# A change to a kernel

A Trainium2 kernel in raw Bass. Each change is traced through the code before it is run; then its result is given, and at the end why.

## The inputs

From the reference program:

~~~python
D_MODEL = 1024
BATCH = 1
SEQ = 1024
DEPTH = 1
MEM_LEN = 256
EPS = 1e-6
SB_HEADS = 16
SB_HEAD_DIM = 64
SB_WIDTH = SB_HEADS * SB_HEAD_DIM
SB_BLOCK = 128
SSD_EXPAND = 2
SSD_INNER = SSD_EXPAND * D_MODEL
SSD_HEAD_DIM = 64
SSD_HEADS = SSD_INNER // SSD_HEAD_DIM
SSD_GROUPS = 4
SSD_HEADS_PER_GROUP = SSD_HEADS // SSD_GROUPS
SSD_STATE = 128
SSD_CONV = 4
SSD_CHUNK = 128
SSD_CONV_DIM = SSD_INNER + 2 * SSD_GROUPS * SSD_STATE
MEM_HEADS = 4
MEM_HEAD_DIM = 256
MEM_WIDTH = MEM_HEADS * MEM_HEAD_DIM
N_BRANCHES = 3
D_FF = 4 * D_MODEL
IN_SIZES = (3 * SB_WIDTH, SSD_INNER, SSD_CONV_DIM, SSD_HEADS, MEM_WIDTH, N_BRANCHES * D_MODEL)
D_IN_PROJ = int(sum(IN_SIZES))
SPLIT_POINTS = tuple(int(v) for v in np.cumsum(IN_SIZES)[:-1])
kernel_name = "hybrid_gated_stickbreak_ssd_memxattn_block"
_drawn_inputs = setup_inputs
def setup_inputs(seed: int = 0) -> dict:
    key = jax.random.key(seed)
    ks = jax.random.split(key, 24)
    nrm = jax.random.normal
    f32 = jnp.float32
    def gain(k, n):
        return 1.0 + 0.05 * nrm(k, (DEPTH, n), f32)
    dt0 = jnp.exp(jax.random.uniform(ks[6], (DEPTH, SSD_HEADS), f32, minval=np.log(1e-3), maxval=np.log(1e-1)))
    dt_bias = dt0 + jnp.log(-jnp.expm1(-dt0))
    return {
        "x": nrm(ks[0], (BATCH, SEQ, D_MODEL), f32),
        "mem": nrm(ks[1], (BATCH, MEM_LEN, D_MODEL), f32),
        "norm_mix_pre": gain(ks[2], D_MODEL),
        "w_in": nrm(ks[3], (DEPTH, D_MODEL, D_IN_PROJ), f32) * D_MODEL ** -0.5,
        "conv_w": nrm(ks[4], (DEPTH, SSD_CONV, SSD_CONV_DIM), f32) * SSD_CONV ** -0.5,
        "conv_b": 0.02 * nrm(ks[5], (DEPTH, SSD_CONV_DIM), f32),
        "dt_bias": dt_bias,
        "a_log": jnp.log(jax.random.uniform(ks[7], (DEPTH, SSD_HEADS), f32, minval=1.0, maxval=16.0)),
        "d_skip": 1.0 + 0.1 * nrm(ks[8], (DEPTH, SSD_HEADS), f32),
        "ssd_norm": gain(ks[9], SSD_INNER),
        "norm_mem": gain(ks[10], D_MODEL),
        "w_mem_kv": nrm(ks[11], (DEPTH, D_MODEL, 2 * MEM_WIDTH), f32) * D_MODEL ** -0.5,
        "w_sb_out": nrm(ks[12], (DEPTH, SB_WIDTH, D_MODEL), f32) * SB_WIDTH ** -0.5,
        "w_ssd_out": nrm(ks[13], (DEPTH, SSD_INNER, D_MODEL), f32) * SSD_INNER ** -0.5,
        "w_mem_out": nrm(ks[14], (DEPTH, MEM_WIDTH, D_MODEL), f32) * MEM_WIDTH ** -0.5,
        "w_o": nrm(ks[15], (DEPTH, D_MODEL, D_MODEL), f32) * D_MODEL ** -0.5,
        "norm_mix_post": gain(ks[16], D_MODEL),
        "norm_mlp_pre": gain(ks[17], D_MODEL),
        "w_up": nrm(ks[18], (DEPTH, D_MODEL, D_FF), f32) * D_MODEL ** -0.5,
        "w_down": nrm(ks[19], (DEPTH, D_FF, D_MODEL), f32) * D_FF ** -0.5,
        "norm_mlp_post": gain(ks[20], D_MODEL),
    }
def setup_inputs(seed=0):
    import zlib
    import numpy as np
    out = dict(_drawn_inputs(seed))
    spreads = {}
    factors = {'conv_b': 16.615, 'norm_mem': 8.0, 'd_skip': 7.632, 'ssd_norm': 8.0}
    for name, (base, spread) in spreads.items():
        noise = np.random.default_rng([zlib.crc32(name.encode()), seed]).standard_normal(out[name].shape)
        drawn = base * np.exp(spread * noise) if base else spread * noise
        out[name] = __import__('jax').numpy.asarray(drawn.astype(out[name].dtype))
    for name, factor in factors.items():
        out[name] = (out[name] * factor).astype(out[name].dtype)
    return out
~~~

## The kernel

This version passes the check below. Parts that the changes do not touch are left out, as marked.

~~~python
from contextlib import ExitStack, contextmanager
import concourse.bass as bass
from concourse import mybir
F32 = mybir.dt.float32
F32R = mybir.dt.float32r
ALU = mybir.AluOpType
ACT = mybir.ActivationFunctionType
AX_X = mybir.AxisListType.X
P = 128
D = 1024
KB = D // P
S = 1024
TB = S // P
# ... lines 14 to 16 left out
EPS = 1e-6
# ... lines 18 to 30 left out
def split3(hi, lo):
    (ah, bh), (al, bl) = hi, lo
    return ((ah, bh), (ah, bl), (al, bh))
def norm_to_feature_major(nc, name, src, tokens, gain, xh, xl, consts):
    n_pairs = tokens // P // 2
    with stage(nc) as ctx:
# ... lines 37 to 43 stand in the diff
        gains = sb("gain", [P, KB])
        turned = ctx.enter_context(nc.psum_tensor(f"{name}_ps", [P, 2, D], F32))
        gain_loaded = sem("gain_loaded")
        loaded = [sem(f"loaded{s}") for s in range(2)]
# ... lines 48 to 51 left out
        hi_done = [sem(f"hi{s}") for s in range(2)]
# ... lines 53 to 55 left out
        def _(sp):
            sp.dma_start(gains[:], gain).then_inc(gain_loaded, 16)
            with sp.Fori(0, n_pairs) as i:
                for s in range(2):
                    sp.wait_ge(normed[s], i)
                    sp.dma_start(x_tile[:, s], src[bass.ds(i * 256 + s * P, P), :]).then_inc(loaded[s], 16)
        @block.scalar
        def _(act):
            with act.Fori(0, n_pairs) as i:
                for s in range(2):
                    act.wait_ge(loaded[s], i * 16 + 16)
# ... lines 67 to 70 left out
                    nc.scalar.activation(root[:, s:s + 1], sums[:, s:s + 1], ACT.Sqrt, scale=1.0 / D,
                                         bias=consts["eps"][:]).then_inc(rooted, 1)
# ... lines 73 to 79 left out
        def _(dve):
            dve.wait_ge(gain_loaded, 16)
            with dve.Fori(0, n_pairs) as i:
                for s in range(2):
# ... lines 84 to 87 left out
                    nc.vector.tensor_scalar(u[:, s], x_tile[:, s], rstd[:, s:s + 1], None,
                                            ALU.mult).then_inc(normed[s], 1)
                for s in range(2):
                    dve.wait_ge(turned_done[s], i + 1)
                    dve.wait_ge(lo_done[s], i)
                    nc.vector.tensor_tensor(
                        scaled[:, s].rearrange("p (k t) -> p k t", k=KB),
                        turned[:, s].rearrange("p (k t) -> p k t", k=KB),
                        gains[:, :, None].broadcast_to([P, KB, P]), ALU.mult).then_inc(gained[s], 1)
                for s in range(2):
                    dve.wait_ge(hi_done[s], i + 1)
                    dve.wait_ge(gained[s], i + 1)
                    hi = xh[:, :, bass.ds(i * 256 + s * P, P)].bitcast(F32)
                    nc.vector.tensor_tensor(xl[:, :, bass.ds(i * 256 + s * P, P)],
                                            scaled[:, s].rearrange("p (k t) -> p k t", k=KB), hi,
                                            ALU.subtract).then_inc(lo_done[s], 1)
        @block.tensor
        def _(pe):
            with pe.Fori(0, n_pairs) as i:
                for s in range(2):
                    pe.wait_ge(normed[s], i + 1)
                    pe.wait_ge(gained[s], i)
                    for k in range(KB):
                        last = nc.tensor.transpose(turned[:, s, k * P:(k + 1) * P], u[:, s, k * P:(k + 1) * P],
# ... lines 112 to 122 stand in the diff
    sp.wait_ge(ring.split[s], i)
    sp.dma_start(ring.raw[:, s], w[bass.ds(row, 1)].rearrange("a p n -> (a p) n")).then_inc(ring.loaded[s], 16)
def split_weights(nc, pool, ring, i, s):
# ... lines 126 to 132 stand in the diff
def product(nc, ring, s, xh, xl, out, tokens):
    n = min(tokens, HALF)
    for h in range(tokens // n):
        for k in range(KB):
            for j, (w, x) in enumerate(split3((ring.hi, xh), (ring.lo, xl))):
                last = nc.tensor.matmul(out[:, h * n:(h + 1) * n], w[:, s, k], x[:, k, h * n:(h + 1) * n],
                                        start=(k == 0 and j == 0), stop=(k == KB - 1 and j == 2))
    return last
def input_projection(nc, w_in, w_dt, conv_w, conv_b, proj, dt_bias, a_log, dt_out, da_out, xh, xl, consts):
    with stage(nc) as ctx:
# ... lines 143 to 150 stand in the diff
        conv = sb("conv", [P, 2, S])
        cw, cb = sb("cw", [P, n_conv, CONV]), sb("cb", [P, n_conv])
        wd, wdh, wdl = sb("wd", [P, KB, 32]), sb("wdh", [P, KB, 32], F32R), sb("wdl", [P, KB, 32], F32R)
        bias_row, a_row = sb("bias", [P, 32]), sb("a", [P, 32])
        raw, capped, soft = (sb(n, [P, TB, 32]) for n in ("dtraw", "dtcap", "dtsoft"))
# ... lines 156 to 159 left out
        evacuated = [sem(f"evac{s}") for s in range(2)]
        stored = [sem(f"stored{s}") for s in range(2)]
# ... lines 162 to 166 left out
        def _(sp):
# ... lines 168 to 171 left out
            with sp.Fori(0, N_IN // 2 - 1) as i:
                for s in range(2):
                    load_weights(sp, ring, w_in, i + 1, s, i * 2 + s + 2)
                    sp.wait_ge(evacuated[s], i + 1)
                    sp.dma_start(proj[bass.ds(i * 2 + s, 1)].rearrange("a p n -> (a p) n"),
                                 out_tile[:, s]).then_inc(stored[s], 16)
            for s in range(2):
                sp.wait_ge(evacuated[s], N_IN // 2)
                sp.dma_start(proj[N_IN - 2 + s], out_tile[:, s]).then_inc(stored[s], 16)
# ... lines 181 to 232 left out
        def _(dve):
# ... lines 234 to 236 left out
            nc.vector.tensor_tensor(raw[:], ps_dt[:], bias_row[:, None, :].broadcast_to([P, TB, 32]),
                                    ALU.add).then_inc(dt_dve, 1)
            dve.wait_ge(dt_dve, 1)
            nc.vector.tensor_scalar(capped[:], raw[:], 40.0, None, ALU.min).then_inc(dt_dve, 1)
            dve.wait_ge(dt_act, 3)
            nc.vector.tensor_tensor(dt_out[:], soft[:], raw[:], ALU.max).then_inc(dt_dve, 1)
            nc.vector.tensor_scalar(a_row[:], a_row[:], -1.0, None, ALU.mult).then_inc(dt_dve, 1)
            dve.wait_ge(dt_dve, 4)
            nc.vector.tensor_tensor(da_out[:], dt_out[:], a_row[:, None, :].broadcast_to([P, TB, 32]),
                                    ALU.mult).then_inc(dt_dve, 1)
            with dve.Fori(0, n_conv // 2) as j:
                for s in range(2):
                    dve.wait_ge(padded_done[s], j + 1)
                    dve.wait_ge(evacuated[s], j + X0 // 2)
                    c = j * 2 + s
                    nc.vector.tensor_scalar(conv[:, s], padded[:, s, 0:S], cw[:, bass.ds(c, 1), 0],
                                            cb[:, bass.ds(c, 1)], ALU.mult, ALU.add).then_inc(conv_step[s], 1)
                    for tap in range(1, CONV):
                        dve.wait_ge(conv_step[s], j * CONV + tap)
                        nc.vector.scalar_tensor_tensor(
                            conv[:, s], padded[:, s, tap:tap + S], cw[:, bass.ds(c, 1), tap], conv[:, s],
                            ALU.mult, ALU.add).then_inc(conv_step[s], 1)
def stick_breaking(nc, proj, y, consts):
    with stage(nc) as ctx:
# ... lines 261 to 267 stand in the diff
        beta, keep = sb("beta", [P, 2, S]), sb("keep", [P, 2, S])
        rest = sb("rest", [P, 2, S + 1])
        w = sb("w", [P, 2, S])
# ... lines 271 to 275 left out
        loaded, v_loaded, qk_hi, qk_split = (sem(n) for n in ("ld", "vld", "qkhi", "qksplit"))
        ones_set = sem("ones")
        scores, beta_done, masked, keep_done, scanned, weighted = (
            sem(n) for n in ("scores", "beta", "masked", "keep", "scanned", "weighted"))
        turned, hi_done, lo_done = sem("turned"), sem("hi"), sem("lo")
        y_done, y_out, stored = sem("ydone"), sem("yout"), sem("stored")
# ... lines 282 to 290 left out
        def _(sp):
            with sp.Fori(0, SB_PAIRS) as p:
                sp.wait_ge(qk_split, p * 2)
                for n, b in enumerate((Q0, K0)):
                    sp.dma_start(qkv[:, n], proj[bass.ds(p + b, 1)].rearrange("a p n -> (a p) n")
                                 ).then_inc(loaded, 16)
                sp.wait_ge(turned, p * U)
                sp.dma_start(qkv[:, 2], proj[bass.ds(p + V0, 1)].rearrange("a p n -> (a p) n")
# ... lines 299 to 361 left out
        def _(act):
            with act.Fori(0, SB_PAIRS) as p:
                def hi(u):
# ... lines 365 to 375 left out
                for i in range(N + LAG):
# ... lines 377 to 385 left out
                    while u < U and units[u][1] == n:
                        hi(u)
                        u += 1
                    if n % 4 == 3:
# ... lines 390 to 392 left out
                        if g == 0:
                            act.wait_ge(stored, p * 16)
# ... lines 395 to 397 left out
        def _(pool):
            with pool.Fori(0, SB_PAIRS) as p:
                def weigh(n):
# ... lines 401 to 404 left out
                    nc.gpsimd.tensor_tensor(w[:, n % 2, 0:cols], beta[:, n % 2, 0:cols],
                                            rest[:, n % 2, S - cols + 1:S + 1], ALU.mult).then_inc(weighted, 1)
                for i in range(N):
# ... lines 408 to 415 stand in the diff
        @block.vector
        def _(dve):
            nc.vector.memset(rest[:, :, S:S + 1], 1.0).then_inc(ones_set, 1)
            dve.wait_ge(ones_set, 1)
            with dve.Fori(0, SB_PAIRS) as p:
                def lo(u):
                    dve.wait_ge(hi_done, p * U + u + 1)
                    out, src = moved(u, wtl, vl)
                    hi = moved(u, wth, vh)[0].bitcast(F32)
                    nc.vector.tensor_tensor(out, src, hi, ALU.subtract).then_inc(lo_done, 1)
                dve.wait_ge(loaded, p * 32 + 32)
# ... lines 427 to 436 left out
                for i in range(N + LAG):
                    if i < N:
                        t = steps[i][1]
                        cols = (t + 1) * P
                        dve.wait_ge(masked, p * N + i + 1)
                        nc.vector.tensor_scalar(keep[:, i % 2, 0:cols], beta[:, i % 2, 0:cols], -1.0, 1.0,
                                                ALU.mult, ALU.add).then_inc(keep_done, 1)
# ... lines 444 to 446 left out
                        nc.vector.tensor_tensor_scan(rest[:, i % 2, S - cols:S][:, ::-1], down, down, 1.0,
                                                     ALU.mult, ALU.bypass).then_inc(scanned, 1)
# ... lines 449 to 452 left out
def ssd(nc, proj, y, dt, da, d_rows, ssd_gain, consts):
    with stage(nc) as ctx:
        def sb(n, shape, dt_=F32):
            return ctx.enter_context(nc.sbuf_tensor(f"ssd_{n}", shape, dt_))
# ... lines 457 to 463 stand in the diff
        bch, bcl = sb("bch", [P, 2, S], F32R), sb("bcl", [P, 2, S], F32R)
        drow, gain = sb("drow", [P, GROUPS * GB]), sb("gain", [P, GROUPS * GB])
        a_cs, to_end = (sb(n, [P, TB, SSD_HEADS]) for n in ("acs", "toend"))
# ... lines 467 to 483 left out
        loaded, z_loaded, stored = sem("loaded"), sem("zloaded"), sem("stored")
        bc_hi, bc_split, skip_done = sem("bchi"), sem("bcsplit"), sem("skip")
        tri_done, bc_turned, x_turned, a_done = (sem(n) for n in ("tri", "bcturned", "xturned", "adone"))
# ... lines 487 to 496 left out
        block = ctx.enter_context(nc.Block())
        @block.sync
        def _(sp):
# ... lines 500 to 506 stand in the diff
                for n, b in enumerate((B0, C0)):
                    sp.dma_start(bcT[:, n], proj[bass.ds(g + b, 1)].rearrange("a p n -> (a p) n")).then_inc(loaded, 16)
                sp.wait_ge(skip_done, g * GB)
                sp.dma_start(xT[:], proj[bass.ds(g * GB + X0, GB)].rearrange("k p n -> p k n")).then_inc(loaded, 16)
                sp.wait_ge(norm_mm, g)
                sp.dma_start(zT[:], proj[bass.ds(g * GB + Z0, GB)].rearrange("k p n -> p k n")).then_inc(z_loaded, 16)
                sp.wait_ge(normed, g * GB + GB)
                sp.dma_start(y[bass.ds(g * GB + Y_SSD, GB)].rearrange("k p n -> p k n"), yT[:]).then_inc(stored, 16)
            sp.wait_ge(stored, 16 * GROUPS)
        @block.tensor
        def _(pe):
            da_all = da[:].rearrange("p c h -> p (c h)")
            nc.tensor.matmul(ps_cs[:, 0], consts["tri"][:], da_all, start=True, stop=True)
            nc.tensor.matmul(ps_cs[:, 1], consts["ones"][:], da_all, start=True, stop=True).then_inc(cs_done, 1)
            with pe.Fori(0, GROUPS) as g:
                def front(c):
                    n = g * TB + c
                    cols = slice(c * P, (c + 1) * P)
                    if c == 0:
                        pe.wait_ge(bc_split, g * 2 + 2)
                        pe.wait_ge(loaded, g * 48 + 48)
                    pe.wait_ge(bt_split, n)
                    pe.wait_ge(cb_done, n)
                    nc.tensor.transpose(ps_bc[:, 0], bcT[:, 0, cols], consts["ident"][:])
# ... lines 531 to 534 left out
                    for b in range(GB):
                        last = nc.tensor.transpose(ps_x[:, 2 * b:2 * b + 2].rearrange("p r d -> p (r d)"),
                                                   xT[:, b, cols], consts["ident"][:])
# ... lines 538 to 544 left out
                        last = nc.tensor.matmul(ps_a[:, 4 * h:4 * h + 4], consts["ones"][:],
                                                tri_da[:, 4 * h:4 * h + 4], start=True, stop=True)
# ... lines 547 to 579 left out
                        last = nc.tensor.matmul(ps_a[:, 4 * h:4 * h + 4], consts["ones"][:],
                                                zT[:, b, h * HALF:(h + 1) * HALF], start=(b == 0), stop=(b == GB - 1))
# ... lines 582 to 654 left out
        def _(dve):
            dve.wait_ge(small_loaded, 32)
            dve.wait_ge(cs_done, 1)
            flat = "p c h -> p (c h)"
# ... lines 659 to 662 left out
            with dve.Fori(0, GROUPS) as g:
# ... lines 664 to 671 left out
                for c in range(TB + 1):
# ... lines 673 to 687 left out
                        nc.vector.tensor_tensor(cb[:], ps_bc[:, 1], consts["tri"][:], ALU.mult).then_inc(cb_done, 1)
# ... lines 689 to 709 left out
                    if c:
# ... lines 711 to 718 left out
                        if c > 1:
                            nc.vector.tensor_tensor(state[:], state[:],
                                                    whole[:, 1 - b, :, None].broadcast_to([P, R, 64]),
                                                    ALU.mult).then_inc(state_scaled, 1)
# ... lines 723 to 731 left out
                nc.vector.tensor_tensor(yT[:], yT[:], zT[:], ALU.mult).then_inc(gated, 1)
                dve.wait_ge(rooted, g + 1)
                nc.vector.reciprocal(rstd[:], rstd[:]).then_inc(inverted, 1)
                dve.wait_ge(inverted, g + 1)
# ... lines 736 to 749 stand in the diff
            for s in range(2):
                load_weights(sp, ring, w_kv, 0, s, s)
            with sp.Fori(0, n_blocks // 2 - 1) as i:
                for s in range(2):
                    load_weights(sp, ring, w_kv, i + 1, s, i * 2 + s + 2)
                    sp.wait_ge(evacuated[s], i + 1)
                    sp.dma_start(kv[bass.ds(i * 2 + s, 1)].rearrange("a p n -> (a p) n"),
                                 out_tile[:, s]).then_inc(stored[s], 16)
            for s in range(2):
                sp.wait_ge(evacuated[s], n_blocks // 2)
                sp.dma_start(kv[n_blocks - 2 + s], out_tile[:, s]).then_inc(stored[s], 16)
            for s in range(2):
                sp.wait_ge(stored[s], 16 * n_blocks // 2)
        @block.gpsimd
        def _(pool):
            with pool.Fori(0, n_blocks // 2) as i:
                for s in range(2):
                    split_weights(nc, pool, ring, i, s)
        @block.tensor
        def _(pe):
            with pe.Fori(0, n_blocks // 2) as i:
                for s in range(2):
                    pe.wait_ge(ring.split[s], i + 1)
                    pe.wait_ge(evacuated[s], i)
                    product(nc, ring, s, xh, xl, ps[:, s], M).then_inc(ring.used[s], 1)
        @block.scalar
        def _(act):
            with act.Fori(0, n_blocks // 2) as i:
                for s in range(2):
                    act.wait_ge(ring.used[s], i + 1)
                    act.wait_ge(stored[s], i * 16)
                    nc.scalar.activation(out_tile[:, s], ps[:, s, 0:M], ACT.Copy).then_inc(evacuated[s], 1)
def memory_attention(nc, proj, kv, y, consts):
    with stage(nc) as ctx:
# ... lines 784 to 790 stand in the diff
        kh, kl = sb("kh", [P, DB, M], F32R), sb("kl", [P, DB, M], F32R)
        vh, vl = sb("vh", [P, MB, M], F32R), sb("vl", [P, MB, M], F32R)
        top, less, total, share = (sb(n, [P, 2]) for n in ("top", "less", "total", "share"))
# ... lines 794 to 800 left out
        loaded, k_hi, q_hi, k_split, q_split = (sem(n) for n in ("ld", "khi", "qhi", "ksplit", "qsplit"))
# ... lines 802 to 804 left out
        turned, pt_hi, pt_split, y_mm, y_out, stored = (
            sem(n) for n in ("turned", "pthi", "ptsplit", "ymm", "yout", "stored"))
        block = ctx.enter_context(nc.Block())
        @block.sync
        def _(sp):
            with sp.Fori(0, MEM_HEADS) as h:
# ... lines 811 to 813 left out
                for dst, src, b in ((kT, kv, 0), (vT, kv, KB), (qT, proj, MQ0)):
                    sp.dma_start(dst[:], src[bass.ds(h * DB + b, DB)].rearrange("k p n -> p k n")).then_inc(loaded, 16)
                sp.wait_ge(y_out, h * 4 + 4)
                sp.dma_start(y[bass.ds(h * DB + Y_MEM, DB)].rearrange("k p n -> p k n"), y_tile[:]).then_inc(stored, 16)
            sp.wait_ge(stored, 16 * MEM_HEADS)
# ... lines 819 to 857 left out
        def _(act):
            with act.Fori(0, MEM_HEADS) as h:
# ... lines 860 to 879 left out
                for u in range(4):
                    d, half = u // 2, u % 2
                    act.wait_ge(y_mm, h * 4 + u + 1)
                    act.wait_ge(stored, h * 16)
# ... lines 884 to 886 left out
        def _(dve):
            with dve.Fori(0, MEM_HEADS) as h:
# ... lines 889 to 894 left out
                for t in range(TB + 1):
                    n = h * TB + t
                    s = slice(t % 2, t % 2 + 1)
                    if t < TB:
# ... lines 899 to 902 left out
                        nc.vector.tensor_scalar(less[:, s], top[:, s], -MEM_SCALE, None, ALU.mult).then_inc(lessened, 1)
# ... lines 904 to 907 left out
                        nc.vector.tensor_scalar(prob[:, t % 2], e[:, t % 2], share[:, s], None,
                                                ALU.mult).then_inc(prob_done, 1)
                    if t:
                        dve.wait_ge(pt_hi, n)
                        cols = slice((t - 1) * P, t * P)
# ... lines 913 to 926 stand in the diff
        ps = ctx.enter_context(nc.psum_tensor("mg_ps", [P, 2, S], F32))
        y_loaded = [sem(f"yld{s}") for s in range(2)]
        gate_loaded = [sem(f"gld{s}") for s in range(2)]
        y_hi, y_split, gated_done, summed = sem("yhi"), sem("ysplit"), sem("gated"), sem("summed")
        multiplied = [sem(f"mult{s}") for s in range(2)]
        cleared = sem("cleared")
        block = ctx.enter_context(nc.Block())
        NP = KB // 2
        @block.sync
        def _(sp):
            for part in range(4):
                for k in range(KB):
                    sp.wait_ge(y_split, part * KB + (k - 1 if k >= 2 else 0))
                    sp.dma_start(raw[:, k % 2], y[part * KB + k]).then_inc(y_loaded[k % 2], 16)
                with sp.Fori(0, NP) as i:
                    for s in range(2):
                        load_weights(sp, ring, w_out, i + part * NP, s, i * 2 + s + part * KB)
                        sp.wait_ge(multiplied[s], i + part * NP)
                        sp.dma_start(gate[:, s], proj[bass.ds(i * 2 + s + G0 + gates_of[part] * KB, 1)]
                                     .rearrange("a p n -> (a p) n")).then_inc(gate_loaded[s], 16)
        @block.gpsimd
        def _(pool):
            with pool.Fori(0, 4 * NP) as i:
# ... lines 950 to 952 left out
        def _(act):
            for part in range(4):
                for k in range(KB):
                    act.wait_ge(y_loaded[k % 2], 16 * (part * NP + k // 2 + 1))
                    if k == 0 and part:
                        for s in range(2):
                            act.wait_ge(ring.used[s], part * NP)
                    nc.scalar.activation(yh[:, k], raw[:, k % 2], ACT.Copy).then_inc(y_hi, 1)
        @block.tensor
        def _(pe):
            for part in range(4):
                pe.wait_ge(y_split, part * KB + KB)
                with pe.Fori(part * NP, part * NP + NP) as i:
                    for s in range(2):
                        pe.wait_ge(ring.split[s], i + 1)
                        pe.wait_ge(multiplied[s], i)
                        product(nc, ring, s, yh, yl, ps[:, s], S).then_inc(ring.used[s], 1)
        @block.vector
        def _(dve):
            nc.vector.memset(merged[:], 0.0).then_inc(cleared, 1)
            dve.wait_ge(cleared, 1)
            for part in range(4):
                for k in range(KB):
                    n = part * KB + k
                    dve.wait_ge(y_hi, n + 1)
                    nc.vector.tensor_tensor(yl[:, k], raw[:, k % 2], yh[:, k].bitcast(F32),
                                            ALU.subtract).then_inc(y_split, 1)
                with dve.Fori(part * NP, part * NP + NP) as i:
                    for s in range(2):
                        dve.wait_ge(ring.used[s], i + 1)
                        dve.wait_ge(gate_loaded[s], i * 16 + 16)
                        dve.wait_ge(summed, i * 2 + s)
                        nc.vector.tensor_tensor(gated[:, s], ps[:, s], gate[:, s], ALU.mult).then_inc(multiplied[s], 1)
                        dve.wait_ge(multiplied[s], i + 1)
                        row = merged[:, bass.ds(i * 2 + s - part * KB, 1)].rearrange("p a n -> p (a n)")
# ... lines 988 to 994 stand in the diff
            for k in range(KB):
                nc.scalar.activation(xh[:, k], x[:, k], ACT.Copy).then_inc(hi_done, 1)
        @block.vector
        def _(dve):
# ... lines 999 to 1009 stand in the diff
            with sp.Fori(0, KB // 2) as i:
                for s in range(2):
                    load_weights(sp, ring, w_o, i, s, i * 2 + s)
        @block.gpsimd
        def _(pool):
            with pool.Fori(0, KB // 2) as i:
                for s in range(2):
                    split_weights(nc, pool, ring, i, s)
        @block.tensor
        def _(pe):
            with pe.Fori(0, KB // 2) as i:
                for s in range(2):
                    pe.wait_ge(ring.split[s], i + 1)
                    pe.wait_ge(evacuated[s], i)
                    product(nc, ring, s, xh, xl, ps[:, s], S).then_inc(ring.used[s], 1)
        @block.scalar
        def _(act):
            with act.Fori(0, KB // 2) as i:
                for s in range(2):
                    act.wait_ge(ring.used[s], i + 1)
                    nc.scalar.activation(mix[:, bass.ds(i * 2 + s, 1)].rearrange("p a n -> p (a n)"), ps[:, s],
                                         ACT.Copy).then_inc(evacuated[s], 1)
def add_normed(nc, name, xT, gain_row, base, dst, consts):
    with stage(nc) as ctx:
# ... lines 1034 to 1040 stand in the diff
        gain_loaded = sem("gain")
        loaded, stored = [sem(f"ld{s}") for s in range(2)], [sem(f"st{s}") for s in range(2)]
        turned, summed, rooted, inverted, scaled_done, added = (
            sem(n) for n in ("turned", "summed", "rooted", "inverted", "scaled_done", "added"))
        block = ctx.enter_context(nc.Block())
        @block.sync
        def _(sp):
            sp.dma_start(gain[:], gain_row).then_inc(gain_loaded, 16)
            for t in range(TB + 1):
                if t < TB:
                    if t >= 2:
                        sp.wait_ge(stored[t % 2], 16 * (t // 2))
                    sp.dma_start(tile[:, t % 2], base[t * P:(t + 1) * P, :]).then_inc(loaded[t % 2], 16)
                if t:
                    sp.wait_ge(added, t)
                    sp.dma_start(dst[(t - 1) * P:t * P, :], tile[:, (t - 1) % 2]).then_inc(stored[(t - 1) % 2], 16)
            for s in range(2):
                sp.wait_ge(stored[s], 16 * TB // 2)
        @block.tensor
        def _(pe):
            for t in range(TB):
                if t >= 2:
                    pe.wait_ge(scaled_done, t - 1)
                for k in range(KB):
                    last = nc.tensor.transpose(ps[:, t % 2, k * P:(k + 1) * P], xT[:, k, t * P:(t + 1) * P],
                                               consts["ident"][:])
                last.then_inc(turned, 1)
        @block.scalar
        def _(act):
            for t in range(TB):
# ... lines 1071 to 1073 left out
                nc.scalar.activation(root[:, t:t + 1], sums[:, t:t + 1], ACT.Sqrt, scale=1.0 / D,
                                     bias=consts["eps"][:]).then_inc(rooted, 1)
        @block.vector
        def _(dve):
            dve.wait_ge(gain_loaded, 16)
            for t in range(TB):
                dve.wait_ge(rooted, t + 1)
                nc.vector.reciprocal(rstd[:, t:t + 1], root[:, t:t + 1]).then_inc(inverted, 1)
                dve.wait_ge(inverted, t + 1)
                nc.vector.scalar_tensor_tensor(scaled[:, t % 2], ps[:, t % 2], rstd[:, t:t + 1], gain[:],
                                               ALU.mult, ALU.mult).then_inc(scaled_done, 1)
# ... lines 1085 to 1097 stand in the diff
        pos_done, sq_done, f_hi, f_split = ([sem(f"{n}{s}") for s in range(2)] for n in ("posdone", "sqdone", "fhi", "fsplit"))
        added = [sem(f"added{s}") for s in range(2)]
        cleared = sem("cleared")
        NP = KB // 2
        block = ctx.enter_context(nc.Block())
        @block.sync
        def _(sp):
            with sp.Fori(0, FF_CHUNKS) as f:
                with sp.Fori(0, NP) as i:
                    for s in range(2):
                        load_weights(sp, ring, w_up, f * 2 * NP + i, s, f * KB + i * 2 + s)
                with sp.Fori(0, NP) as i:
                    for s in range(2):
                        load_weights(sp, ring, w_down, f * 2 * NP + NP + i, s, f * KB + i * 2 + s)
        @block.gpsimd
        def _(pool):
            with pool.Fori(0, FF_CHUNKS * 2 * NP) as i:
# ... lines 1115 to 1117 left out
        def _(pe):
            with pe.Fori(0, FF_CHUNKS) as f:
                with pe.Fori(0, NP) as i:
                    for s in range(2):
                        pe.wait_ge(ring.split[s], f * 2 * NP + i + 1)
# ... lines 1123 to 1132 stand in the diff
        @block.scalar
        def _(act):
            with act.Fori(0, FF_CHUNKS) as f:
                with act.Fori(0, NP) as i:
                    for s in range(2):
                        act.wait_ge(ring.used[s], f * 2 * NP + i + 1)
                        act.wait_ge(sq_done[s], f * NP + i)
                        nc.scalar.activation(positive[:, s], ps[:, s], ACT.Relu).then_inc(pos_done[s], 1)
                        act.wait_ge(sq_done[s], f * NP + i + 1)
# ... lines 1142 to 1144 left out
        def _(dve):
            nc.vector.memset(out[:], 0.0).then_inc(cleared, 1)
            dve.wait_ge(cleared, 1)
            with dve.Fori(0, FF_CHUNKS) as f:
                with dve.Fori(0, NP) as i:
                    for s in range(2):
                        dve.wait_ge(pos_done[s], f * NP + i + 1)
                        dve.wait_ge(f_split[s], f * NP + i)
                        nc.vector.tensor_tensor(square[:, s], positive[:, s], positive[:, s],
                                                ALU.mult).then_inc(sq_done[s], 1)
                        dve.wait_ge(f_hi[s], f * NP + i + 1)
                        one = bass.ds(i * 2 + s, 1)
                        nc.vector.tensor_tensor(fl[:, one].rearrange("p a n -> p (a n)"), square[:, s],
                                                fh[:, one].rearrange("p a n -> p (a n)").bitcast(F32),
                                                ALU.subtract).then_inc(f_split[s], 1)
                with dve.Fori(0, NP) as i:
                    for s in range(2):
                        dve.wait_ge(ring.used[s], f * 2 * NP + NP + i + 1)
                        row = out[:, bass.ds(i * 2 + s, 1)].rearrange("p a n -> p (a n)")
                        nc.vector.tensor_tensor(row, ps[:, s], row, ALU.add).then_inc(added[s], 1)
def set_constants(nc, consts):
    with stage(nc) as ctx:
        set_, shaped = (nc.alloc_semaphore("const_set")), (nc.alloc_semaphore("const_shaped"))
# ... lines 1168 to 1194 stand in the diff
            input_projection(nc, a["w_in"], a["w_dt"], a["conv_w"], a["conv_b"], proj,
                             a["dt_bias"].broadcast_to([P, 32]), a["a_log"].broadcast_to([P, 32]), dt, da, xh, xl, consts)
        stick_breaking(nc, proj, y, consts)
        ssd(nc, proj, y, dt, da, a["d_skip"], a["ssd_norm"], consts)
# ... lines 1199 to 1214 stand in the diff
    x = {k: np.asarray(v) for k, v in inputs.items()}
    n_qkv_z_xbc, n_dt = Q0 * P + MQ0 * P, SSD_HEADS
    w_in = x["w_in"][0]
    def tiles(w):
        r, c = w.shape[0] // D, w.shape[1] // P
        return np.ascontiguousarray(w.reshape(r, KB, P, c, P).transpose(0, 3, 2, 1, 4).reshape(r * c, P, D))
    def columns(v):
        return np.ascontiguousarray(v.reshape(-1, P).T)
    return {
# ... lines 1224 to 1234 left out
        "w_mem_kv": tiles(x["w_mem_kv"][0]),
        "w_branch": tiles(np.concatenate([x["w_sb_out"][0], x["w_ssd_out"][0], x["w_mem_out"][0]], axis=0)),
        "w_o": tiles(x["w_o"][0]), "w_up": tiles(x["w_up"][0]), "w_down": tiles(x["w_down"][0]),
# ... lines 1238 to 1253 left out
~~~

## The check

Each version is built for the chip and then run in the instruction-level simulator with its race detector on. The run must end, and the outputs must be finite and agree with the reference within bounds. A version can fail by a data race, a semaphore race, a deadlock, NaN or inf, wrong values, a read of memory that it has not written, or a refusal by the build. The simulator fills memory that was never written with NaN and refuses most reads of bytes that still belong to an earlier tile.

## Change 1, to the kernel above

~~~diff
--- before.py
+++ after.py
@@ -37,7 +37,7 @@
         def sb(n, shape, dt=F32):
             return ctx.enter_context(nc.sbuf_tensor(f"{name}_{n}", shape, dt))
         def sem(n):
-            return (nc.alloc_semaphore(f"{name}_{n}"))
+            return nc.alloc_semaphore(f"{name}_{n}")
         x_tile, u, square = sb("x", [P, 2, D]), sb("u", [P, 2, D]), sb("sq", [P, D])
         scaled = sb("scaled", [P, 2, D])
         sums, root, rstd = sb("sums", [P, 2]), sb("root", [P, 2]), sb("rstd", [P, 2])
@@ -112,11 +112,12 @@
                                                    consts["ident"][:])
                     last.then_inc(turned_done[s], 1)
 class Ring:
-    def __init__(self, nc, ctx, name):
+    def __init__(self, nc, ctx, name, consts):
+        self.ones = consts["one"]
         self.raw = ctx.enter_context(nc.sbuf_tensor(f"{name}_w", [P, 2, D], F32))
         self.hi = ctx.enter_context(nc.sbuf_tensor(f"{name}_wh", [P, 2, KB, P], F32R))
         self.lo = ctx.enter_context(nc.sbuf_tensor(f"{name}_wl", [P, 2, KB, P], F32R))
-        s = [(nc.alloc_semaphore(f"{name}_{n}{i}")) for n in ("loaded", "hi", "split", "used")
+        s = [nc.alloc_semaphore(f"{name}_{n}{i}") for n in ("loaded", "hi", "split", "used")
              for i in range(2)]
         self.loaded, self.hi_done, self.split, self.used = s[0:2], s[2:4], s[4:6], s[6:8]
 def load_weights(sp, ring, w, i, s, row):
@@ -126,7 +127,8 @@
     pool.wait_ge(ring.loaded[s], i * 16 + 16)
     pool.wait_ge(ring.used[s], i)
     flat = "p k n -> p (k n)"
-    nc.gpsimd.tensor_copy(ring.hi[:, s].rearrange(flat), ring.raw[:, s]).then_inc(ring.hi_done[s], 1)
+    nc.gpsimd.tensor_tensor(ring.hi[:, s].rearrange(flat), ring.raw[:, s], ring.ones[:].broadcast_to([P, D]),
+                            ALU.mult).then_inc(ring.hi_done[s], 1)
     pool.wait_ge(ring.hi_done[s], i + 1)
     nc.gpsimd.tensor_tensor(ring.lo[:, s].rearrange(flat), ring.raw[:, s],
                             ring.hi[:, s].rearrange(flat).bitcast(F32), ALU.subtract).then_inc(ring.split[s], 1)
@@ -143,8 +145,8 @@
         def sb(n, shape, dt=F32):
             return ctx.enter_context(nc.sbuf_tensor(f"in_{n}", shape, dt))
         def sem(n):
-            return (nc.alloc_semaphore(f"in_{n}"))
-        ring = Ring(nc, ctx, "in")
+            return nc.alloc_semaphore(f"in_{n}")
+        ring = Ring(nc, ctx, "in", consts)
         n_conv = C0 + GROUPS - X0
         out_tile = sb("out", [P, 2, S])
         padded = sb("padded", [P, 2, CONV - 1 + S])
@@ -261,7 +263,7 @@
         def sb(n, shape, dt=F32):
             return ctx.enter_context(nc.sbuf_tensor(f"sb_{n}", shape, dt))
         def sem(n):
-            return (nc.alloc_semaphore(f"sb_{n}"))
+            return nc.alloc_semaphore(f"sb_{n}")
         qkv = sb("qkv", [P, 3, S])
         qkh, qkl = sb("qkh", [P, 2, S], F32R), sb("qkl", [P, 2, S], F32R)
         vh, vl = sb("vh", [P, TB, P], F32R), sb("vl", [P, TB, P], F32R)
@@ -408,8 +410,7 @@
                     t = steps[i][1]
                     diag = beta[:, i % 2, t * P:(t + 1) * P]
                     pool.wait_ge(beta_done, p * N + i + 1)
-                    nc.gpsimd.affine_select(out=diag, in_=diag, pattern=[[-1, P]], compare_op=ALU.is_gt, fill=0.0,
-                                            base=0, channel_multiplier=1).then_inc(masked, 1)
+                    nc.gpsimd.tensor_tensor(diag, diag, consts["before"][:], ALU.mult).then_inc(masked, 1)
                     if i:
                         weigh(i - 1)
                 weigh(N - 1)
@@ -457,7 +458,7 @@
         def ps(n, shape):
             return ctx.enter_context(nc.psum_tensor(f"ssd_{n}", shape, F32))
         def sem(n):
-            return (nc.alloc_semaphore(f"ssd_{n}"))
+            return nc.alloc_semaphore(f"ssd_{n}")
         R = HPG
         xT, zT, yT = sb("xT", [P, GB, S]), sb("zT", [P, GB, S]), sb("yT", [P, GB, S])
         bcT = sb("bcT", [P, 2, S])
@@ -500,7 +501,6 @@
             sp.dma_start(drow[:], d_rows).then_inc(small_loaded, 16)
             sp.dma_start(gain[:], ssd_gain).then_inc(small_loaded, 16)
             with sp.Fori(0, GROUPS) as g:
-                sp.wait_ge(bc_split, g * 2)
                 sp.wait_ge(ce_done, g * TB)
                 sp.wait_ge(x_turned, g * TB)
                 sp.wait_ge(bc_turned, g * TB)
@@ -736,14 +736,14 @@
                 for b in range(GB):
                     nc.vector.scalar_tensor_tensor(yT[:, b], yT[:, b], gain[:, bass.ds(g * GB + b, 1)], rstd[:],
                                                    ALU.mult, ALU.mult).then_inc(normed, 1)
-def memory_keys_values(nc, w_kv, kv, xh, xl):
+def memory_keys_values(nc, w_kv, kv, xh, xl, consts):
     with stage(nc) as ctx:
-        ring = Ring(nc, ctx, "kv")
+        ring = Ring(nc, ctx, "kv", consts)
         n_blocks = 2 * KB
         out_tile = ctx.enter_context(nc.sbuf_tensor("kv_out", [P, 2, M], F32))
         ps = ctx.enter_context(nc.psum_tensor("kv_ps", [P, 2, HALF], F32))
-        evacuated = [(nc.alloc_semaphore(f"kv_evac{s}")) for s in range(2)]
-        stored = [(nc.alloc_semaphore(f"kv_stored{s}")) for s in range(2)]
+        evacuated = [nc.alloc_semaphore(f"kv_evac{s}") for s in range(2)]
+        stored = [nc.alloc_semaphore(f"kv_stored{s}") for s in range(2)]
         block = ctx.enter_context(nc.Block())
         @block.sync
         def _(sp):
@@ -784,7 +784,7 @@
         def sb(n, shape, dt=F32):
             return ctx.enter_context(nc.sbuf_tensor(f"ma_{n}", shape, dt))
         def sem(n):
-            return (nc.alloc_semaphore(f"ma_{n}"))
+            return nc.alloc_semaphore(f"ma_{n}")
         DB = 2
         qT, kT, vT = sb("qT", [P, DB, S]), sb("kT", [P, DB, M]), sb("vT", [P, DB, M])
         qh, ql = sb("qh", [P, DB, S], F32R), sb("ql", [P, DB, S], F32R)
@@ -913,14 +913,14 @@
                         nc.vector.tensor_tensor(ptl[:, :, cols],
                                                 ps_t[:, (t - 1) % 2, 0:M].rearrange("p (m t) -> p m t", m=MB),
                                                 pth[:, :, cols].bitcast(F32), ALU.subtract).then_inc(pt_split, 1)
-def merge_branches(nc, w_out, proj, y, merged):
+def merge_branches(nc, w_out, proj, y, merged, consts):
     gates_of = (0, 1, 1, 2)
     with stage(nc) as ctx:
         def sb(n, shape, dt=F32):
             return ctx.enter_context(nc.sbuf_tensor(f"mg_{n}", shape, dt))
         def sem(n):
-            return (nc.alloc_semaphore(f"mg_{n}"))
-        ring = Ring(nc, ctx, "mg")
+            return nc.alloc_semaphore(f"mg_{n}")
+        ring = Ring(nc, ctx, "mg", consts)
         raw = sb("raw", [P, 2, S])
         yh, yl = sb("yh", [P, KB, S], F32R), sb("yl", [P, KB, S], F32R)
         gate, gated = sb("gate", [P, 2, S]), sb("gated", [P, 2, S])
@@ -988,7 +988,7 @@
                         nc.vector.tensor_tensor(row, row, gated[:, s], ALU.add).then_inc(summed, 1)
 def split_blocks(nc, name, x, xh, xl):
     with stage(nc) as ctx:
-        hi_done = (nc.alloc_semaphore(f"{name}_hi"))
+        hi_done = nc.alloc_semaphore(f"{name}_hi")
         block = ctx.enter_context(nc.Block())
         @block.scalar
         def _(act):
@@ -999,11 +999,11 @@
             for k in range(KB):
                 dve.wait_ge(hi_done, k + 1)
                 nc.vector.tensor_tensor(xl[:, k], x[:, k], xh[:, k].bitcast(F32), ALU.subtract)
-def output_projection(nc, w_o, xh, xl, mix):
+def output_projection(nc, w_o, xh, xl, mix, consts):
     with stage(nc) as ctx:
-        ring = Ring(nc, ctx, "wo")
+        ring = Ring(nc, ctx, "wo", consts)
         ps = ctx.enter_context(nc.psum_tensor("wo_ps", [P, 2, S], F32))
-        evacuated = [(nc.alloc_semaphore(f"wo_evac{s}")) for s in range(2)]
+        evacuated = [nc.alloc_semaphore(f"wo_evac{s}") for s in range(2)]
         block = ctx.enter_context(nc.Block())
         @block.sync
         def _(sp):
@@ -1034,7 +1034,7 @@
         def sb(n, shape, dt=F32):
             return ctx.enter_context(nc.sbuf_tensor(f"{name}_{n}", shape, dt))
         def sem(n):
-            return (nc.alloc_semaphore(f"{name}_{n}"))
+            return nc.alloc_semaphore(f"{name}_{n}")
         gain, tile, square, scaled = sb("gain", [P, D]), sb("tile", [P, 2, D]), sb("sq", [P, D]), sb("scaled", [P, 2, D])
         sums, root, rstd = sb("sums", [P, TB]), sb("root", [P, TB]), sb("rstd", [P, TB])
         ps = ctx.enter_context(nc.psum_tensor(f"{name}_ps", [P, 2, D], F32))
@@ -1085,13 +1085,13 @@
                 dve.wait_ge(scaled_done, t + 1)
                 dve.wait_ge(loaded[t % 2], 16 * (t // 2 + 1))
                 nc.vector.tensor_tensor(tile[:, t % 2], tile[:, t % 2], scaled[:, t % 2], ALU.add).then_inc(added, 1)
-def mlp(nc, w_up, w_down, xh, xl, out):
+def mlp(nc, w_up, w_down, xh, xl, out, consts):
     with stage(nc) as ctx:
         def sb(n, shape, dt=F32):
             return ctx.enter_context(nc.sbuf_tensor(f"ff_{n}", shape, dt))
         def sem(n):
-            return (nc.alloc_semaphore(f"ff_{n}"))
-        ring = Ring(nc, ctx, "ff")
+            return nc.alloc_semaphore(f"ff_{n}")
+        ring = Ring(nc, ctx, "ff", consts)
         fh, fl = sb("fh", [P, KB, S], F32R), sb("fl", [P, KB, S], F32R)
         positive, square = sb("pos", [P, 2, S]), sb("sq", [P, 2, S])
         ps = ctx.enter_context(nc.psum_tensor("ff_ps", [P, 2, S], F32))
@@ -1123,10 +1123,10 @@
                         pe.wait_ge(pos_done[s], f * NP + i)
                         pe.wait_ge(added[s], f * NP)
                         product(nc, ring, s, xh, xl, ps[:, s], S).then_inc(ring.used[s], 1)
-                for s in range(2):
-                    pe.wait_ge(f_split[s], f * NP + NP)
                 with pe.Fori(0, NP) as i:
                     for s in range(2):
+                        for r in range(2):
+                            pe.wait_ge(f_split[r], f * NP + NP)
                         pe.wait_ge(ring.split[s], f * 2 * NP + NP + i + 1)
                         pe.wait_ge(added[s], f * NP + i)
                         product(nc, ring, s, fh, fl, ps[:, s], S).then_inc(ring.used[s], 1)
@@ -1168,27 +1168,29 @@
         block = ctx.enter_context(nc.Block())
         @block.gpsimd
         def _(pool):
-            for name, value in (("ident", 0.0), ("tri", 1.0), ("ones", 1.0), ("one", 1.0), ("eps", EPS)):
+            for name, value in (("ident", 0.0), ("tri", 1.0), ("before", 1.0), ("ones", 1.0), ("one", 1.0), ("eps", EPS)):
                 nc.gpsimd.memset(consts[name][:], value).then_inc(set_, 1)
-            pool.wait_ge(set_, 5)
-            ident, tri = consts["ident"][:], consts["tri"][:]
+            pool.wait_ge(set_, 6)
+            ident, tri, before = consts["ident"][:], consts["tri"][:], consts["before"][:]
             nc.gpsimd.affine_select(out=ident, in_=ident, pattern=[[-1, P]], compare_op=ALU.not_equal, fill=1.0,
                                     base=0, channel_multiplier=1).then_inc(shaped, 1)
             nc.gpsimd.affine_select(out=tri, in_=tri, pattern=[[1, P]], compare_op=ALU.is_ge, fill=0.0,
                                     base=0, channel_multiplier=-1).then_inc(shaped, 1)
+            nc.gpsimd.affine_select(out=before, in_=before, pattern=[[-1, P]], compare_op=ALU.is_gt, fill=0.0,
+                                    base=0, channel_multiplier=1).then_inc(shaped, 1)
 def layer(nc, a, out, scratch):
     proj, y, kv, h = (scratch[n] for n in ("proj", "y", "kv", "h"))
     with ExitStack() as ctx:
         def sb(c, n, shape, dt=F32):
             return c.enter_context(nc.sbuf_tensor(n, shape, dt))
-        consts = {n: sb(ctx, n, [P, P]) for n in ("ident", "tri", "ones")}
+        consts = {n: sb(ctx, n, [P, P]) for n in ("ident", "tri", "before", "ones")}
         consts |= {n: sb(ctx, n, [P, 1]) for n in ("one", "eps")}
         set_constants(nc, consts)
         dt, da = sb(ctx, "dt", [P, TB, SSD_HEADS]), sb(ctx, "da", [P, TB, SSD_HEADS])
         with ExitStack() as c:
             xh, xl = sb(c, "memh", [P, KB, M], F32R), sb(c, "meml", [P, KB, M], F32R)
             norm_to_feature_major(nc, "nm", a["mem"], M, a["norm_mem"], xh, xl, consts)
-            memory_keys_values(nc, a["w_mem_kv"], kv, xh, xl)
+            memory_keys_values(nc, a["w_mem_kv"], kv, xh, xl, consts)
         with ExitStack() as c:
             xh, xl = sb(c, "uh", [P, KB, S], F32R), sb(c, "ul", [P, KB, S], F32R)
             norm_to_feature_major(nc, "nu", a["x"], S, a["norm_mix_pre"], xh, xl, consts)
@@ -1199,16 +1201,16 @@
         memory_attention(nc, proj, kv, y, consts)
         with ExitStack() as c:
             merged = sb(c, "merged", [P, KB, S])
-            merge_branches(nc, a["w_branch"], proj, y, merged)
+            merge_branches(nc, a["w_branch"], proj, y, merged, consts)
             xh, xl = sb(c, "mh", [P, KB, S], F32R), sb(c, "ml", [P, KB, S], F32R)
             split_blocks(nc, "ms", merged, xh, xl)
-            output_projection(nc, a["w_o"], xh, xl, merged)
+            output_projection(nc, a["w_o"], xh, xl, merged, consts)
             add_normed(nc, "h1", merged, a["norm_mix_post"].broadcast_to([P, D]), a["x"], h, consts)
         with ExitStack() as c:
             xh, xl = sb(c, "vh", [P, KB, S], F32R), sb(c, "vl", [P, KB, S], F32R)
             norm_to_feature_major(nc, "nh", h, S, a["norm_mlp_pre"], xh, xl, consts)
             ff = sb(c, "ff", [P, KB, S])
-            mlp(nc, a["w_up"], a["w_down"], xh, xl, ff)
+            mlp(nc, a["w_up"], a["w_down"], xh, xl, ff, consts)
             add_normed(nc, "h2", ff, a["norm_mlp_post"].broadcast_to([P, D]), h, out, consts)
 def lay_out(inputs):
     import numpy as np
~~~

### Trace

1. The diff in order.
 - `norm_to_feature_major`, `Ring.__init__`, `input_projection`, `stick_breaking`, `ssd`, `memory_keys_values`, `memory_attention`, `merge_branches`, `split_blocks`, `output_projection`, `add_normed`, `mlp`: parentheses round `nc.alloc_semaphore` dropped.
 - `Ring.__init__`: takes `consts`, keeps `self.ones = consts["one"]`, a [128, 1] tensor.
 - `split_weights`: `tensor_copy` into `ring.hi` becomes a multiply by the broadcast `ring.ones`; same `hi_done` increment.
 - `stick_breaking`: `affine_select` on `diag` becomes a multiply by `consts["before"]`; same `masked` increment.
 - `ssd`: SP loses `sp.wait_ge(bc_split, g * 2)`.
 - `mlp`: the PE's `f_split` waits move from in front of the second `Fori` into its body.
 - `set_constants`: a sixth memset, the wait goes 5 to 6, a third `affine_select`.
 - `layer`: `before` [128, 128] allocated; `consts` passed to four callees.

2. The parentheses. `(f(x))` without a comma is `f(x)`, not a tuple, so the semaphores are the same objects with the same names. The list in `Ring` still holds 4 x 2 = 8 semaphores, cut as 0:2, 2:4, 4:6, 6:8.

3. Signatures. `Ring(` is called for "in", "kv", "mg", "wo" and "ff", each now with `consts`. `input_projection` already had `consts` as its last parameter. The calls of `memory_keys_values`, `merge_branches`, `output_projection` and `mlp` in `layer` all gained the argument, in last place as in the definitions. No printed caller is left on an old signature.

4. The multiply in `split_weights`. The output is `ring.hi[:, s].rearrange("p k n -> p (k n)")`, [128, 1024] in F32R. Inputs are `ring.raw[:, s]`, [128, 1024], and `ring.ones[:].broadcast_to([P, D])`, [128, 1] stretched to [128, 1024]. All are in SBUF, which GpSimd may reach. The next instruction already is a GpSimd `tensor_tensor` with an F32R output, so the output type is not new to that form. Is the value the same? The factor comes from the memset of `one` to 1.0, and x * 1.0 is x before the output conversion. Should the conversion differ from the copy's in a last bit, `lo = raw - hi` takes up the difference, because `hi` is read back from memory. The three products of `split3` then still carry the weight.

5. Ordering round it. For s=0, i=0: Pool waits `loaded[0]` >= 16 and `used[0]` >= 0, writes `hi`, waits `hi_done[0]` >= 1, writes `lo`, increments `split[0]`. At i=1: `loaded` >= 32, `used` >= 1, so the PE has finished with slot 0 before `hi` is overwritten; at the last trip of "kv", i=7, 128 and 7. SP reloads `raw` only after `split[s]` >= i, which follows the `lo` instruction; that one waited for `hi_done`, so both reads of `raw` are over. The new operand `one` is written only in `set_constants`, an earlier stage. Does anything order that write with the read? Consumers of `ident` and `eps` in the next stage wait on no constant semaphore either, so it rests on the end of the block or stage, whose definition is left out. Here producer and consumer are both Pool, but the Trainium skill's GPSIMD page warns that consecutive Pool instructions are no barrier between Q7 cores. Each core serves its own 16 partitions of both instructions, and `one` is read on the partition where it was written. The access has no cross-core form.

6. The mask. `affine_select` kept the input where 0 + p - j > 0 and put 0.0 elsewhere. `before` starts at 1.0 and goes through pattern `[[-1, P]]`, base 0, `channel_multiplier=1`, `is_gt`, fill 0.0: 1.0 for p > j, 0.0 for p <= j. Samples: p=0 gives a zero row; p=5, j=4 gives 1; p=j gives 0; p=127, j=126 gives 1. The strictness and the direction agree with the old select. Shapes: `diag` is `beta[:, i % 2, t*128:(t+1)*128]`, [128, 128], as is `before`.

7. Could multiplication bring a NaN that the fill had hidden? Only if `beta` on or above the diagonal is inf or NaN, or was never written. The producing activation is left out. The printed `keep = 1 - beta`, followed by a product scan, treats `beta` as a stick-breaking fraction. The old kernel read `diag` as a whole also, and `beta_done` >= p*N+i+1 covers it. The gains enlarged in the inputs (`norm_mem`, `ssd_norm`, `d_skip`, `conv_b`) do not feed the q and k projections, so moderate scores are expected. This remains a small residue.

8. Who orders the in-place multiply? Pool waits for `beta_done`; DVE waits `masked` >= p*N+i+1 before reading `beta`; `weigh(i - 1)` uses the other slot. Increments stay one per step, so `masked` reaches N per pair as before.

9. The removed `bc_split` wait. The DMA into `bcT` for group g must follow the hi and lo splits of group g-1. Remaining waits of SP: `ce_done`, `x_turned`, `bc_turned`, each g*8. In the PE's `front(c)` at c=0 stands `pe.wait_ge(bc_split, g * 2 + 2)` ahead of all transposes. For g=1, SP needs `x_turned` >= 8; its transposes are issued by the PE after the c=0 wait of group 0, `bc_split` >= 2. So reaching 8 implies `bc_split` >= 2, exactly the removed threshold. For g=3: 24 turned implies the group 2 wait, `bc_split` >= 6 = g*2. At g=0 the removed wait was for 0. The increment of `x_turned` is on a left-out line, but the name and the `last =` transpose of `xT` place it on the PE. The chain is split -> `bc_split` -> PE wait -> transposes -> `x_turned` -> SP: semaphore edges plus PE program order, no claim about DMA order.

10. Could the hi split still be reading `bcT`? `bc_hi` is the first half of the split, and the wait of the lo part on it is left out; the old wait named `bc_split` too, so its cover is preserved by the chain. No other wait was removed, and `skip_done`, `norm_mm` and `normed` stay.

11. `mlp`. At f=0 the second loop's first trip, s=0, waits `f_split[0]` >= 4 and `f_split[1]` >= 4 before the first product that reads `fh` and `fl`; later trips ask the same again and pass. At f=3: 16 and 16. Can they starve? DVE's first inner loop makes 4 increments per slot per f, and needs only first-loop PE products. `added` >= f*NP+i, from DVE's second loop, is unchanged. The index `r` does not shadow `s`, so `ring.split[s]` and `ps[:, s]` keep their slot. No cycle.

12. `set_constants`. Six memsets each increment `set_`, and the wait is 6, so every select reads finished bytes, `before` included. `shaped` goes to 3; no printed line waits for 2, and the left-out first lines hold its allocation. The names in the loop match the dictionary in `layer`: ident, tri, before, ones, one, eps.

13. Space: `before` adds 512 bytes per partition. The fullest printed stage is `mlp`: constants 4*512+8 = 2056, `dt` and `da` 2048, `xh`, `xl`, `ff` 98304, ring 24576, `fh` and `fl` 65536, `positive` and `square` 16384. Sum 208904 bytes against about 212,800, leaving about 3,900; padding two [128, 1] tensors does not use that up. The `ssd` and `stick_breaking` totals cannot be formed, as allocations are left out; their printed parts are far smaller.

14. Weighing. No step leaves a fault. The riskiest access is the reload of `bcT` without the direct wait, closed by `pe.wait_ge(bc_split, g * 2 + 2)` ahead of the transposes that SP waits for. Next come the multiply mask, if `beta` were not finite, and the SBUF margin. The forecast is that the version passes.

Verdict before the run: it passes the check (chance of passing: 94 in 100).

### Result

The version passed the check.

## Why change 1 passed

A near version was refused by the build:

~~~text
AssertionError: tensor_tensor on nc.gpsimd: max with in0 dt.float32, in1 dt.float32 and out dt.float32r has no Pool-engine datapath: with a floating-point out the Pool engine runs only pow, or add, subtract and mult on floating-point inputs (neuron-cc: NCC_IBIR766 "the Pool engine only supports pow/add/subtract/mult for float TensorTensor", or NCC_IXCG966 / NCC_IXCG083 when in0 is a 32- or 64-bit integer); use nc.vector.tensor_tensor
  line 1192, in layer: memory_keys_values(nc, a["w_mem_kv"], kv, xh, xl)
  line 762, in memory_keys_values: @block.gpsimd
  line 766, in _: split_weights(nc, pool, ring, i, s)
[cut]
~~~

From that version to this one (the hunks that bear on the fault; 10 others are left out):

~~~diff
--- before.py
+++ after.py
@@ -113,5 +113,6 @@
                     last.then_inc(turned_done[s], 1)
 class Ring:
-    def __init__(self, nc, ctx, name):
+    def __init__(self, nc, ctx, name, consts):
+        self.ones = consts["one"]
         self.raw = ctx.enter_context(nc.sbuf_tensor(f"{name}_w", [P, 2, D], F32))
         self.hi = ctx.enter_context(nc.sbuf_tensor(f"{name}_wh", [P, 2, KB, P], F32R))
@@ -127,6 +128,6 @@
     pool.wait_ge(ring.used[s], i)
     flat = "p k n -> p (k n)"
-    raw = ring.raw[:, s]
-    nc.gpsimd.tensor_tensor(ring.hi[:, s].rearrange(flat), raw, raw, ALU.max).then_inc(ring.hi_done[s], 1)
+    nc.gpsimd.tensor_tensor(ring.hi[:, s].rearrange(flat), ring.raw[:, s], ring.ones[:].broadcast_to([P, D]),
+                            ALU.mult).then_inc(ring.hi_done[s], 1)
     pool.wait_ge(ring.hi_done[s], i + 1)
     nc.gpsimd.tensor_tensor(ring.lo[:, s].rearrange(flat), ring.raw[:, s],
~~~

The place most open to breaking is the rewritten instruction in `split_weights`. Its output `ring.hi` is F32R, so the operation itself must be one that the Pool engine runs with a floating-point output. The near version wrote `raw, raw, ALU.max`, and the build refused it. By the message, with a floating-point output Pool runs only `pow`, or add, subtract and mult on floating-point inputs. That rule comes from the message. This version writes `ring.raw[:, s], ring.ones[:].broadcast_to([P, D])` with `ALU.mult`, which is on the list, with float32 inputs and the same F32R output. The following `ALU.subtract` is on it too, and so is the `ALU.mult` by `consts["before"]`.

The new operand is sound as well. `("one", 1.0)` is memset in `set_constants`, before any `Ring` is built, and every `Ring(` call passes `consts`. Multiplying by 1.0 keeps the weight. `lo` is formed from `hi` read back after `pool.wait_ge(ring.hi_done[s], i + 1)`, so it takes up any rounding of `hi`.

The dropped `sp.wait_ge(bc_split, g * 2)` is likely covered by the PE's `pe.wait_ge(bc_split, g * 2 + 2)` through `x_turned`, whose increment is left out.

On a chip. No chip run of this version is shown, and a pass in the simulator leaves that open.

The trace in hindsight. The forecast was right. Step 4 bore on the decisive line but tested only the memory, the F32R output and the value; it never asked whether Pool has the operation `ALU.mult`, the one point on which the near version fell. Step 11 is false in "needs only first-loop PE products": for f >= 1 the DVE must first finish the second loop of f-1, which waits for `ring.used[s]` up to f * 8, second-loop products included. There is still no cycle. Step 12 is false in "the left-out first lines hold its allocation": the allocation of `shaped` is printed, in `set_, shaped = (nc.alloc_semaphore("const_set")), (nc.alloc_semaphore("const_shaped"))`; nothing else in the step rests on that. Steps 7, 9 and 10 rested in part on left-out lines. Step 13's sum recounts to 208904 bytes, leaving about 3,900. The pass settles the space and, for the simulator, the finite `beta` and the reload of `bcT`.

To carry over. When a copy on GpSimd is rewritten as `tensor_tensor`, check the ALU operation as well as the operand types and memory: by the build's message, a floating-point output on Pool allows only `pow`, or add, subtract and mult on floating-point inputs.
